# A change to a kernel

A Trainium2 kernel in raw Bass. Each change is traced through the code before it is run; then its result is given, and at the end why.

## The inputs

From the reference program:

~~~python
D_MODEL = 1024
BATCH = 1
SEQ = 256
DEPTH = 1
C_CONV = D_MODEL
K_CONV = 31
HEAD_DIM = 64
N_HEADS = D_MODEL // HEAD_DIM
N_KV_HEADS = N_HEADS // 8
GROUP = N_HEADS // N_KV_HEADS
WINDOW = 128
Q_BLOCK = 128
N_EXPERTS = 32
TOP_K = 4
D_FF = D_MODEL
SWIGLU_LIMIT = 7.0
SWIGLU_ALPHA = 1.702
MOE_BLOCK = 128
EPS = 1e-5
N_GLU = 2 * C_CONV
N_Q = N_HEADS * HEAD_DIM
N_KV = N_KV_HEADS * HEAD_DIM
N_GATE = 2 * D_MODEL
N_IN = N_GLU + N_Q + 2 * N_KV + N_GATE
kernel_name = "hybrid_conformer_swa_sink_alibi_moe"
_drawn_inputs = setup_inputs
def setup_inputs(seed: int = 0) -> dict:
    key = jax.random.key(seed)
    ks = jax.random.split(key, 26)
    f = jnp.float32
    nrm = lambda k, shape, s: jax.random.normal(k, shape, f) * s
    D, F, E = D_MODEL, D_FF, N_EXPERTS
    return {
        "x": nrm(ks[0], (BATCH, SEQ, D), 1.0),
        "g_mix": 1.0 + nrm(ks[1], (D,), 0.05),
        "w_in": nrm(ks[2], (D, N_IN), D ** -0.5),
        "b_in": nrm(ks[3], (N_IN,), 0.02),
        "conv_w": nrm(ks[4], (K_CONV, C_CONV), K_CONV ** -0.5),
        "conv_b": nrm(ks[5], (C_CONV,), 0.02),
        "conv_ln_g": 1.0 + nrm(ks[6], (C_CONV,), 0.05),
        "conv_ln_b": nrm(ks[7], (C_CONV,), 0.02),
        "w_conv_out": nrm(ks[8], (C_CONV, D), C_CONV ** -0.5),
        "b_conv_out": nrm(ks[9], (D,), 0.02),
        "attn_sinks": nrm(ks[10], (N_HEADS,), 0.5),
        "w_attn_out": nrm(ks[11], (N_Q, D), N_Q ** -0.5),
        "b_attn_out": nrm(ks[12], (D,), 0.02),
        "w_out": nrm(ks[13], (D, D), D ** -0.5),
        "g_ffn": 1.0 + nrm(ks[14], (D,), 0.05),
        "w_router": nrm(ks[15], (D, E), D ** -0.5),
        "b_router": nrm(ks[16], (E,), 0.01),
        "w_gate": nrm(ks[17], (E, D, F), D ** -0.5),
        "b_gate": nrm(ks[18], (E, F), 0.02),
        "w_up": nrm(ks[19], (E, D, F), D ** -0.5),
        "b_up": nrm(ks[20], (E, F), 0.02),
        "w_down": nrm(ks[21], (E, F, D), F ** -0.5),
        "b_down": nrm(ks[22], (E, D), 0.02),
        "g_final": 1.0 + nrm(ks[23], (D,), 0.05),
    }
def setup_inputs(seed=0):
    import zlib
    import numpy as np
    out = dict(_drawn_inputs(seed))
    spreads = {}
    factors = {'conv_ln_b': 3.074, 'b_gate': 6.501, 'b_up': 8.0, 'b_down': 6.139}
    for name, (base, spread) in spreads.items():
        noise = np.random.default_rng([zlib.crc32(name.encode()), seed]).standard_normal(out[name].shape)
        drawn = base * np.exp(spread * noise) if base else spread * noise
        out[name] = __import__('jax').numpy.asarray(drawn.astype(out[name].dtype))
    for name, factor in factors.items():
        out[name] = (out[name] * factor).astype(out[name].dtype)
    return out
~~~

## The kernel

This version passes the check below. Parts that the changes do not touch are left out, as marked.

~~~python
import concourse.bass as bass
from concourse import mybir
from contextlib import ExitStack
P = 128
D = 1024
T = 256
TT = T // P
C = D // P
KTAPS = 31
HD = 64
NH = 16
NE = 32
TOPK = 4
CAP = 64
# ... lines 15 to 24 left out
PIECE = 2048
COLS = PIECE // C
KPP = PIECE // D
N_GLU, N_Q, N_KV = 2 * D, D, 2 * 2 * HD
GLU_COLS = [off + COLS * i for i in range(D // COLS) for off in (0, D)]
IN_COLS = GLU_COLS + [N_GLU + COLS * i for i in range((N_Q + N_KV + 2 * D) // COLS)]
NZ = len(IN_COLS)
N_GLUP = len(GLU_COLS)
N_QP = N_Q // COLS
KV_PIECE = N_GLUP + N_QP
GATE0 = KV_PIECE + 1
NO = D // COLS
NW = D // (P * KPP)
CONV0 = NZ
ATTN0 = NZ + NO
WOUT0 = NZ + 2 * NO
FRONT = WOUT0 + NW
# ... lines 42 to 48 left out
VEC = {}
_row = 0
for _name, _n in (("g_mix", D), ("b_in", N_GLU + N_Q + N_KV + 2 * D), ("conv_b", D), ("conv_ln_g", D),
                  ("conv_ln_b", D), ("b_conv_out", D), ("b_attn_out", D), ("g_ffn", D)):
# ... lines 53 to 58 stand in the diff
    ACT = mybir.ActivationFunctionType
    X = mybir.AxisListType.X
    ctx = ExitStack()
    with ctx:
        def sb(name, shape, dt=f32):
            return ctx.enter_context(nc.sbuf_tensor(name, shape, dt))
        def sem(name):
            return ctx.enter_context(nc.semaphore(name))
# ... lines 67 to 74 left out
        def part(off, *dims):
# ... lines 76 to 82 left out
        hT = part(HT0, C, T)
        u = part(U0, C, KTAPS - 1 + T)
        qT = part(QT0, C, T)
# ... lines 86 to 92 stand in the diff
        sc = attn[:, 0:6 * 4 * P].rearrange("p (b j s) -> p b j s", b=2, j=4)
        pt = attn[:, 6 * 4 * P:].rearrange("p (k s) -> p k s", k=3)
        vrows = attn[0:VROWS, 0:P]
        cw = attn[:, P:P + C * KTAPS].rearrange("p (c k) -> p c k", c=C)
        sigb = sb("glu_sigmoid", [P, 2, 2, T])
        vecs = sb("vectors", [P, VROWS])
        gfours = sb("g_ffn_by_fours", [P, C])
# ... lines 100 to 106 stand in the diff
        ndist = sb("minus_distance", [P, 2 * P])
        iota = sb("slot_iota", [P, 2, CAP])
        sinks = sb("sinks", [P, NH])
        brt = sb("b_router", [P, NE])
# ... lines 111 to 116 stand in the diff
        sneg = sb("softmax_minus_max", [P, 2, 2, 4])
        ssum = sb("softmax_sum", [P, 2, 2, 4])
        ssnk = sb("softmax_sink", [P, 2, 2, 4])
        sinks8 = sb("sinks_over_scale", [P, NH])
        m8 = sb("top8", [P, TT, 8])
        quota = sb("router_small", [P, 4, TT])
        member_h = sb("member_bf16", [P, TT, NE], bf16)
# ... lines 124 to 141 left out
        cen = cv
# ... lines 143 to 146 left out
        hfT = cv
        rt = over(kpad, 0, 6 * TT, NE).rearrange("p (k t) e -> p k t e", k=6)
        wT = vT[0:NE, :]
        logits, member, cnt, flag = (over(kpad, 384, TT, NE), over(kpad, 448, TT, NE), over(kpad, 512, NE),
                                     over(kpad, 544, PASSES - 1, NE))
# ... lines 152 to 161 left out
        bsel = over(cv, 1664, CAP)
        bdown = glu_work
# ... lines 164 to 170 stand in the diff
        pos, blockno, eids, zero96, enum = (over(kpad, 96, 96), over(kpad, 192, EXTRA), over(kpad, 208, EXTRA),
                                            over(kpad, 224, 96), over(kpad, 320, NE))
# ... lines 173 to 179 stand in the diff
        bgu_loaded, bdown_loaded, gfin_loaded, out_stored = sem("bgu_loaded"), sem("bdown_loaded"), sem("gfin_loaded"), sem("out_stored")
        moe_full = [sem(f"moe_full{i}") for i in range(MSLOTS)]
# ... lines 182 to 194 stand in the diff
        dve = sem("dve_step")
        vecs_out, cw_out, xh_ready, hT_ready, v_out = sem("vecs_out"), sem("cw_out"), sem("xh_ready"), sem("hT_ready"), sem("v_out")
# ... lines 197 to 204 stand in the diff
                                                                sem("weights_ready"), sem("wT_out"))
        le_exp, rstd_ready, cnt_out = sem("le_exp"), sem("rstd_ready"), sem("cnt_out")
        n_ready, ov_ready, ov_step = sem("n_ready"), sem("ov_ready"), sem("ov_step")
        sel_ready, gathered, xg_out, xT_done, xT_ready = sem("sel_ready"), sem("gathered"), sem("xg_out"), sem("xT_done"), sem("xT_ready")
        selw_ready, swT_done, swT_out = sem("selw_ready"), sem("swT_done"), sem("swT_out")
        gmin_ready, sig_ready, act_steps, act_ready = sem("gmin_ready"), sem("sig_ready"), sem("act_steps"), sem("act_ready")
        actT_done, actT_out, yb_out = sem("actT_done"), sem("actT_out"), sem("yb_out")
        y_done, gain_on, ysum_ready, ysum_ready2 = sem("y_done"), sem("gain_on"), sem("ysum_ready"), sem("ysum_ready2")
        def vec(name, c, rows=slice(0, P)):
# ... lines 214 to 216 left out
        def by_rows(n):
            return ring[:, n % SLOTS, :].rearrange("p (k n) -> p k n", k=KPP)
        def in_rows(flat):
            return flat.rearrange("q (i p k) -> q i p k", p=P, k=EROWS)
        def by_fours(flat):
            return flat.rearrange("q (i k p) -> q i p k", p=P, k=EROWS)
# ... lines 223 to 234 left out
        block = ctx.enter_context(nc.Block())
        @block.sync
# ... lines 237 to 245 stand in the diff
                sp.dma_start(dst, src).then_inc(slot_full[n % SLOTS], 16)
            w_in = t_in["w_in"].rearrange("(c p) n -> p c n", p=P)
# ... lines 248 to 305 left out
        def _(pool):
            own = [0]
            def step(ins):
                own[0] += 1
                ins.then_inc(consts, 1)
                pool.wait_ge(consts, own[0])
            step(pool.memset(ident[:], 0.0))
            step(pool.affine_select(out=ident[:], in_=ident[:], compare_op=ALU.not_equal, fill=1.0, base=0,
                                    pattern=[[-1, P]], channel_multiplier=1))
# ... lines 315 to 321 stand in the diff
            pool.dma_start(gfours[:].rearrange("p (i k) -> p i k", k=EROWS),
                           t_in["g_ffn"].rearrange("(i p k) -> p i k", p=P, k=EROWS)).then_inc(gfours_loaded, 16)
# ... lines 324 to 346 left out
            for i in range(N_GLUP // 2):
                pool.wait_ge(z_out, 2 * i + 2)
                pool.tensor_tensor(u[:, 2 * i:2 * i + 2, KTAPS - 1:], u[:, 2 * i:2 * i + 2, KTAPS - 1:],
                                   sigb[:, i % 2], ALU.mult).then_inc(u_ready, 1)
            pool.wait_ge(cwT, 1)
            pool.dma_start(bgate, t_in["b_gate"]).then_inc(bgu_loaded, 16)
            pool.dma_start(bup, t_in["b_up"]).then_inc(bgu_loaded, 16)
            pool.wait_ge(silu_ready, 1)
            pool.dma_start(bdown[0:NE, :], t_in["b_down"]).then_inc(bdown_loaded, 16)
            pool.wait_ge(bdown_used, 1)
# ... lines 357 to 370 stand in the diff
                    last = act.activation(dst[j], bank[n % 3][:, j * T:(j + 1) * T], func,
                                          bias=vec("b_in", IN_COLS[n] // P + j))
                return last.then_inc(z_out, 1)
            for i in range(N_GLUP // 2):
# ... lines 375 to 377 left out
                act.wait_ge(piece_done, 2 * i + 2)
                for j in range(2):
                    last = act.activation(sigb[:, i % 2, j, :], bank[(2 * i + 1) % 3][:, j * T:(j + 1) * T], ACT.Sigmoid,
                                          bias=vec("b_in", IN_COLS[2 * i + 1] // P + j))
# ... lines 382 to 398 stand in the diff
                if q >= 1:
                    act.wait_ge(pv_done, q)
                for k in range(3):
                    act.wait_ge(pt_done, 3 * q + k + 1)
                    act.activation(pt[:, k, :], bank[6 + k % 2][:], ACT.Copy).then_inc(pt_out, 1)
            def attention_out(q):
                act.wait_ge(pv_done, q + 1)
                for n in range(TT):
                    last = act.activation(oT[:, 2 * q:2 * q + 2, n * P:(n + 1) * P],
                                          bank[6 + n][:, 0:T].rearrange("p (c s) -> p c s", c=2), ACT.Copy)
                last.then_inc(ot_out, 1)
            def exponentials(q):
                act.wait_ge(s_masked, q + 1)
                for j in range(4):
                    for n, (lo, hi) in enumerate(((0, P), (P, 3 * P))):
                        act.activation(sc[:, q % 2, j, lo:hi], sc[:, q % 2, j, lo:hi], ACT.Exp, scale=SCALE,
                                       bias=sneg[:, q % 2, n, j:j + 1], accum_out=ssum[:, q % 2, n, j:j + 1])
                act.activation(ssnk[:, q % 2], ssnk[:, q % 2], ACT.Exp).then_inc(exps, 1)
            for i in range(4):
# ... lines 418 to 456 stand in the diff
                act.wait_ge(gathered, k + 1)
                act.activation(xg, G[:], ACT.Copy).then_inc(xg_out, 1)
            def moe_block(b, then_gather=True):
                act.wait_ge(gmin_ready, b + 1)
                act.activation(sig, gmin, ACT.Sigmoid, scale=ALPHA).then_inc(sig_ready, 1)
# ... lines 462 to 476 left out
            with act.If(NE < n_blocks):
                copy_xg(NE)
                with act.Fori(NE, NBLK) as b:
# ... lines 480 to 486 stand in the diff
            for t in range(TT):
                act.wait_ge(y_done, t + 1)
                for h in range(2):
                    if h == 1:
                        act.wait_ge(gain_on, 2 * t + 1)
                    act.activation((gmin, hidden)[h], Y[t][h][:], ACT.Square, accum_out=ss[:, 2 + h, t:t + 1]).then_inc(squares, 1)
# ... lines 493 to 495 left out
                act.activation(std[:, 0, t:t + 1], ss[:, 2, t:t + 1], ACT.Sqrt, scale=1.0 / D,
                               bias=eps[:, 0:1]).then_inc(stds, 1)
            half_scaled(TT - 1)
        @block.vector
        def _(dv):
            own = [0]
            def step(ins):
                own[0] += 1
                ins.then_inc(dve, 1)
                dv.wait_ge(dve, own[0])
            def normed_x(t):
                dv.wait_ge(stds, t + 1)
                step(dv.reciprocal(rstd[:, 0, t:t + 1], std[:, 0, t:t + 1]))
# ... lines 509 to 516 stand in the diff
                for i in range(2):
                    dv.wait_ge(xTp, 2 * t + i + 1)
                    dv.tensor_tensor(hT[:, 4 * i:4 * i + 4, t * P:(t + 1) * P],
# ... lines 520 to 533 stand in the diff
                    for j in range(2):
                        src = u[:, bass.ds(2 * i + j, 1), k:k + T].rearrange("p a t -> p (a t)")
                        dst = cv[:, bass.ds(2 * i + j, 1), :].rearrange("p a t -> p (a t)")
# ... lines 537 to 544 left out
            def mask_and_max(q):
                heads = slice(4 * q, 4 * q + 4)
                dv.wait_ge(s_done, q + 1)
                if q == 0:
                    dv.wait_ge(consts, 10)
                if q >= 2:
                    dv.wait_ge(pt_done, 3 * (q - 1))
                for j in range(4):
                    slope = SLOPES[4 * q + j] / SCALE
# ... lines 554 to 560 stand in the diff
                snk = sinks8[:, heads].unsqueeze(1).to_broadcast([P, 2, 4])
# ... lines 562 to 564 left out
                dv.tensor_tensor(ssnk[:, q % 2], sneg[:, q % 2], snk, ALU.add).then_inc(s_masked, 1)
            def divide(q):
                dv.wait_ge(exps, q + 1)
                step(dv.tensor_tensor(ssum[:, q % 2], ssum[:, q % 2], ssnk[:, q % 2], ALU.add))
                step(dv.reciprocal(ssum[:, q % 2], ssum[:, q % 2]))
                for n, (lo, hi) in enumerate(((0, P), (P, 3 * P))):
                    last = dv.tensor_tensor(sc[:, q % 2, :, lo:hi], sc[:, q % 2, :, lo:hi],
                                            ssum[:, q % 2, n, :].unsqueeze(2).to_broadcast([P, 4, hi - lo]), ALU.mult)
                last.then_inc(p_ready, 1)
            def out_piece(k, i):
                n = (CONV0, ATTN0)[k] + i
                dv.wait_ge(piece_done, n + 1)
                dv.wait_ge(gates_on, 1)
                for j in range(2):
                    c = 2 * i + j
                    last = dv.scalar_tensor_tensor(gates[:, k * C + c, :], bank[n % 3][:, j * T:(j + 1) * T],
                                                   vec(("b_conv_out", "b_attn_out")[k], c), gates[:, k * C + c, :],
                                                   ALU.add, ALU.mult)
                last.then_inc(y_out, 1)
# ... lines 584 to 586 left out
                def step(ins):
                    own[0] += 1
                    ins.then_inc(ov_step, 1)
                    dv.wait_ge(ov_step, own[0])
# ... lines 591 to 621 left out
            dv.wait_ge(vtr, 1)
# ... lines 623 to 639 stand in the diff
            for c in range(C):
                last = dv.tensor_scalar(cen[:, c, :], cen[:, c, :], vec("conv_ln_g", c), vec("conv_ln_b", c), ALU.mult, ALU.add)
# ... lines 642 to 651 stand in the diff
                dv.wait_ge(y_out, NO + i + 1)
# ... lines 653 to 698 stand in the diff
                                         member, ALU.add, ALU.mult))
# ... lines 700 to 758 left out
            for t in range(TT):
# ... lines 760 to 773 stand in the diff
        def _(pe):
            pe.wait_ge(consts, 2)
            def to_columns(src, t, banks, ready, done):
                pe.wait_ge(ready, t + 1)
                for i in range(2):
                    for j in range(4):
                        c = 4 * i + j
# ... lines 781 to 795 stand in the diff
                    if m < NZ:
                        pe.wait_ge(z_out, m + 1)
# ... lines 798 to 829 stand in the diff
                        last = pe.transpose(bank[6 + k % 2][:, j * P:(j + 1) * P],
                                            sc[:, q % 2, j, k * P:(k + 1) * P], ident[:])
                    last.then_inc(pt_done, 1)
            def attend(q):
                pe.wait_ge(pt_out, 3 * q + 3)
                kv = slice(q // 2 * HD, (q // 2 + 1) * HD)
                for dst, keys, k, start, stop in ((6, 0, 0, True, True), (7, 0, 1, True, False), (7, 1, 2, False, True)):
                    for par in range(2):
                        probs = pt[:, k, :].rearrange("p (c two s) -> p c two s", c=2, two=2)[:, :, par, :]
                        last = pe.matmul(bank[dst][par * HD:(par + 1) * HD, 0:T], v[:, keys, kv], probs,
                                         start=start, stop=stop)
                last.then_inc(pv_done, 1)
            def sum_over_partitions(k, masked, done):
# ... lines 843 to 852 stand in the diff
            scores(0)
            for i in range(1, 5):
# ... lines 855 to 933 stand in the diff
                    for h in range(2):
# ... lines 935 to 1048 left out
~~~

## The check

Each version is built for the chip and then run in the instruction-level simulator with its race detector on. The run must end, and the outputs must be finite and agree with the reference within bounds. A version can fail by a data race, a semaphore race, a deadlock, NaN or inf, wrong values, a read of memory that it has not written, or a refusal by the build. The simulator fills memory that was never written with NaN and refuses most reads of bytes that still belong to an earlier tile.

## Change 1, to the kernel above

~~~diff
--- before.py
+++ after.py
@@ -53,6 +53,7 @@
     VEC[_name] = (_row, _n // P)
     _row += _n // P
 VROWS = _row
+NEW_PARTS = ([(0, 512), (512, 1024)], [(0, 512), (512, 768), (768, 1024)])
 def build(nc, t_in, out):
     f32, bf16, i32 = mybir.dt.float32, mybir.dt.bfloat16, mybir.dt.int32
     ALU = mybir.AluOpType
@@ -86,7 +87,7 @@
         gates = part(GATES0_, 2 * C, T)
         xh = sb("x_normed", [P, TT, D])
         cv = sb("conv_out", [P, C, T])
-        kpad = sb("kT_zero_padded", [P, 4, T])
+        kpad = sb("kT_twice", [P, 4, T])
         vT = sb("vT", [P, T])
         v = sb("v_tok", [P, TT, P])
         attn = part(ATTN0_, ATTN_LEN)
@@ -100,7 +101,6 @@
         rows_d = sb("conv_w_rows_then_biases", [2 * NE, D])
         cwrows = rows_d[0:KTAPS, :]
         ident = sb("ident", [P, P])
-        ident4 = sb("four_idents", [P, NE])
         ones = sb("ones", [P, P])
         ones_h = sb("ones_bf16", [P, P], bf16)
         before = sb("strictly_before", [P, P], bf16)
@@ -111,6 +111,7 @@
         wrt = sb("w_router", [P, C, NE])
         eps = sb("eps", [P, 1])
         ss = sb("sums_of_squares", [P, 4, TT])
+        ss_new = sb("sums_of_squares_by_parts", [P, TT, 3])
         std = sb("stds", [P, 2, TT])
         rstd = sb("rstds", [P, 2, TT])
         smax = sb("softmax_max", [P, 2, 4])
@@ -164,7 +165,6 @@
         bgate, bup = rows_d[0:NE, :], rows_d[NE:2 * NE, :]
         gfin = glu_work
         ysum = xh
-        logit_parts = over(kpad, 640, TT, P)
         tab = over(gates, 0, EXTRA, (PASSES - 1) * NE)
         tab2 = over(gates, 1536, EXTRA, (PASSES - 1) * NE)
         rel = over(kpad, 0, PASSES - 1, NE)
@@ -173,7 +173,9 @@
         bank = [ctx.enter_context(nc.psum_tensor(f"bank{i}", [P, 512], f32)) for i in range(8)]
         Y = [[bank[2 * t + h] for h in range(2)] for t in range(TT)]
         A, B, G, DN = bank[4], bank[5], bank[6], bank[7]
-        ROUTER_BANKS = ((0, 1), (2, 7))
+        RESIDUAL_BANKS = ((3, 4), (5, 6, 7))
+        ROUTER_BANKS = ((0, 1), (2, 0, 1))
+        LOGITS = [bank[4][:, 128 + t * NE:128 + (t + 1) * NE] for t in range(TT)]
         x_loaded = [sem(f"x_loaded{t}") for t in range(TT)]
         vecs_loaded, small_loaded, k_swapped = sem("vecs_loaded"), sem("small_loaded"), sem("k_swapped")
         gfours_loaded = sem("gfours_loaded")
@@ -182,13 +184,14 @@
         further_full = [sem(f"further_full{i}") for i in range(MPE)]
         slot_full = [sem(f"slot_full{i}") for i in range(SLOTS)]
         piece_done = sem("piece_done")
-        consts = sem("consts")
+        squares_new, ss_sum, stds_new, rstd_new = sem("squares_new"), sem("ss_sum"), sem("stds_new"), sem("rstd_new")
+        consts, gmix_loaded, cw_loaded, s_upper = sem("consts"), sem("gmix_loaded"), sem("cw_loaded"), sem("s_upper")
         u_zero, u_ready = sem("u_zero"), sem("u_ready")
         squares, squares_dve, stds = sem("squares"), sem("squares_dve"), sem("stds")
         z_out, gates_on = sem("z_out"), sem("gates_on")
         ln_sq, ln_std, ln_sig = sem("ln_sq"), sem("ln_std"), sem("ln_sig")
         exps, pt_out, ot_out = sem("exps"), sem("pt_out"), sem("ot_out")
-        vecsT, cwT, xTp = sem("vecsT"), sem("cwT"), sem("xTp")
+        gmixT, vecsT, cwT, xTp = sem("gmixT"), sem("vecsT"), sem("cwT"), sem("xTp")
         vtr, s_done, pt_done, pv_done, ln_mean, ln_var = (sem("vtr"), sem("s_done"), sem("pt_done"), sem("pv_done"),
                                                           sem("ln_mean"), sem("ln_var"))
         hfT_done, logit_done, rank_done = sem("hfT_done"), sem("logit_done"), sem("rank_done")
@@ -197,8 +200,8 @@
         taps = sem("taps")
         s_masked, p_ready = sem("s_masked"), sem("p_ready")
         ln_cen, ln_z, silu_ready, sums_ready = sem("ln_cen"), sem("ln_z"), sem("silu_ready"), sem("sums_ready")
-        residual_done, k_zeroed = sem("residual_done"), sem("k_zeroed")
-        mean_out, ident4_ready, parts_done, parts_out = sem("mean_out"), sem("ident4_ready"), sem("parts_done"), sem("parts_out")
+        residual_done = sem("residual_done")
+        mean_out = sem("mean_out")
         logits_out, x_added, bdown_used = sem("logits_out"), sem("x_added"), sem("bdown_used")
         y_out, mixed_ready, xnew_ready = sem("y_out"), sem("mixed_ready"), sem("xnew_ready")
         hfT_ready, le_ready, member_ready, weights_ready, wT_out = (sem("hfT_ready"), sem("le_ready"), sem("member_ready"),
@@ -237,9 +240,7 @@
         def _(sp):
             for t in range(TT):
                 sp.dma_start(x[:, t, :], t_in["x"][0, t * P:(t + 1) * P, :]).then_inc(x_loaded[t], 16)
-            for name, (row, n) in VEC.items():
-                sp.dma_start(vrows[row:row + n, :], t_in[name].rearrange("(c p) -> c p", p=P)).then_inc(vecs_loaded, 16)
-            sp.dma_start(cwrows, t_in["conv_w"]).then_inc(vecs_loaded, 16)
+            sp.dma_start(vrows[0:C, :], t_in["g_mix"].rearrange("(c p) -> c p", p=P)).then_inc(gmix_loaded, 16)
             def fetch(n, dst, src):
                 if n >= SLOTS:
                     sp.wait_ge(piece_done, n - SLOTS + 1)
@@ -315,7 +316,6 @@
             step(pool.memset(eps[:], EPS))
             assert own[0] == 3
             pool.memset(u[:, :, 0:KTAPS - 1], 0.0).then_inc(u_zero, 1)
-            pool.memset(kpad[:], 0.0).then_inc(k_zeroed, 1)
             pool.dma_start(sinks[:], t_in["attn_sinks"].partition_broadcast(P)).then_inc(small_loaded, 16)
             pool.dma_start(brt[:], t_in["b_router"].partition_broadcast(P)).then_inc(small_loaded, 16)
             pool.dma_start(wrt[:], t_in["w_router"].rearrange("(c p) e -> p c e", p=P)).then_inc(small_loaded, 16)
@@ -357,14 +357,22 @@
             pool.dma_start(gfin, t_in["g_final"].partition_broadcast(P)).then_inc(gfin_loaded, 16)
         @block.scalar
         def _(act):
+            act.preload_act_table(ACT.Sqrt)
+            def load_vec(name):
+                row, n = VEC[name]
+                act.dma_start(vrows[row:row + n, :], t_in[name].rearrange("(c p) -> c p", p=P)).then_inc(vecs_loaded, 16)
+            for name in ("b_in", "conv_b", "conv_ln_g", "conv_ln_b"):
+                load_vec(name)
             act.wait_ge(consts, 3)
-            act.preload_act_table(ACT.Sqrt)
             for t in range(TT):
                 act.wait_ge(x_loaded[t], 16)
                 act.activation(xh[:, t, :], x[:, t, :], ACT.Square, accum_out=ss[:, 0, t:t + 1]).then_inc(squares, 1)
                 act.wait_ge(squares, t + 1)
                 act.activation(std[:, 0, t:t + 1], ss[:, 0, t:t + 1], ACT.Sqrt, scale=1.0 / D, bias=eps[:, 0:1]).then_inc(stds, 1)
-            act.wait_ge(vecs_out, 1)
+            for name in ("b_conv_out", "b_attn_out", "g_ffn"):
+                load_vec(name)
+            act.dma_start(cwrows, t_in["conv_w"]).then_inc(cw_loaded, 16)
+            act.wait_ge(vecs_out, 2)
             def evacuate(n, dst, func=ACT.Identity):
                 act.wait_ge(piece_done, n + 1)
                 for j in range(2):
@@ -382,17 +390,16 @@
                 last.then_inc(z_out, 1)
             for i in range(N_QP):
                 evacuate(N_GLUP + i, [qT[:, 2 * i + j, :] for j in range(2)])
-            act.wait_ge(k_zeroed, 1)
             act.wait_ge(piece_done, KV_PIECE + 1)
             for g in range(2):
                 rows = slice(g * HD, (g + 1) * HD)
-                act.activation(kpad[rows, 3 * g, :], bank[KV_PIECE % 3][rows, 0:T], ACT.Identity,
+                act.activation(kpad[rows, g, :], bank[KV_PIECE % 3][rows, 0:T], ACT.Identity,
                                bias=vec("b_in", IN_COLS[KV_PIECE] // P, rows))
             act.activation(vT[:], bank[KV_PIECE % 3][:, T:2 * T], ACT.Identity,
                            bias=vec("b_in", IN_COLS[KV_PIECE] // P + 1)).then_inc(z_out, 1)
             act.wait_ge(z_out, KV_PIECE + 1)
             for g in range(2):
-                act.dma_start(kpad[(1 - g) * HD:(2 - g) * HD, g + 1, :], kpad[g * HD:(g + 1) * HD, 3 * g, :]).then_inc(k_swapped, 16)
+                act.dma_start(kpad[(1 - g) * HD:(2 - g) * HD, g, :], kpad[g * HD:(g + 1) * HD, g, :]).then_inc(k_swapped, 16)
             def gate_piece(i):
                 evacuate(GATE0 + i, [gates[:, 2 * i + j, :] for j in range(2)])
             def transposed_probs(q):
@@ -418,39 +425,46 @@
                 gate_piece(i)
             exponentials(0)
             gate_piece(4)
-            transposed_probs(0)
             act.wait_ge(ln_cen, 1)
             act.wait_ge(u_ready, N_GLUP // 2)
             act.activation(sq, cen[:], ACT.Square).then_inc(ln_sq, 1)
+            gate_piece(5)
+            transposed_probs(0)
             exponentials(1)
-            gate_piece(5)
-            attention_out(0)
-            transposed_probs(1)
-            exponentials(2)
             gate_piece(6)
             act.wait_ge(ln_var, 1)
             act.activation(ln_stds, bank[3][:, 0:T], ACT.Sqrt, scale=1.0 / D, bias=eps[:, 0:1]).then_inc(ln_std, 1)
-            attention_out(1)
-            transposed_probs(2)
+            attention_out(0)
+            transposed_probs(1)
+            act.preload_act_table(ACT.Sigmoid)
             act.wait_ge(ln_z, 1)
             act.activation(sq, cen[:], ACT.Sigmoid).then_inc(ln_sig, 1)
             gate_piece(7)
-            attention_out(2)
+            attention_out(1)
+            exponentials(2)
             act.wait_ge(z_out, NZ)
             act.activation(gates[:], gates[:], ACT.Sigmoid).then_inc(gates_on, 1)
+            transposed_probs(2)
             exponentials(3)
+            attention_out(2)
             transposed_probs(3)
             attention_out(3)
             act.preload_act_table(ACT.Sqrt)
+            def new_x_squares(t):
+                for k, (lo, hi) in enumerate(NEW_PARTS[t]):
+                    act.wait_ge(xnew_ready, len(NEW_PARTS[0]) * t + k + 1)
+                    act.activation(xh[:, t, lo:hi], x[:, t, lo:hi], ACT.Square,
+                                   accum_out=ss_new[:, t, k:k + 1]).then_inc(squares_new, 1)
+                act.wait_ge(ss_sum, t + 1)
+                act.activation(std[:, 1, t:t + 1], ss[:, 1, t:t + 1], ACT.Sqrt, scale=1.0 / D,
+                               bias=eps[:, 0:1]).then_inc(stds_new, 1)
+            def new_x_normed(t):
+                act.wait_ge(rstd_new, t + 1)
+                act.activation(by_fours(xh[:, t, :]), in_rows(x[:, t, :]), ACT.Copy, scale=rstd[:, 1, t:t + 1]).then_inc(xh_ready, 1)
             for t in range(TT):
-                act.wait_ge(xnew_ready, t + 1)
-                act.activation(xh[:, t, :], x[:, t, :], ACT.Square, accum_out=ss[:, 1, t:t + 1]).then_inc(squares, 1)
-            act.wait_ge(squares, 2 * TT)
-            act.activation(std[:, 1, :], ss[:, 1, :], ACT.Sqrt, scale=1.0 / D, bias=eps[:, 0:1]).then_inc(stds, 1)
+                new_x_squares(t)
+                new_x_normed(t)
             act.preload_act_table(ACT.Exp)
-            act.wait_ge(rstd_ready, 1)
-            for t in range(TT):
-                act.activation(by_fours(xh[:, t, :]), in_rows(x[:, t, :]), ACT.Copy, scale=rstd[:, 1, t:t + 1]).then_inc(xh_ready, 1)
             act.wait_ge(le_ready, 1)
             act.activation(rt[:, 4], rt[:, 4], ACT.Exp).then_inc(le_exp, 1)
             def copy_xg(k):
@@ -480,7 +494,7 @@
                     with act.If(b < n_blocks):
                         moe_block(b)
             def half_scaled(t):
-                act.wait_ge(rstd_ready, 2 + t)
+                act.wait_ge(rstd_ready, 1 + t)
                 act.wait_ge(gain_on, 2 * t + 1)
                 act.activation(ysum[:, t, 512:], ysum[:, t, 512:], ACT.Copy, scale=rstd[:, 0, t:t + 1]).then_inc(ysum_ready2, 1)
             act.preload_act_table(ACT.Sqrt)
@@ -509,8 +523,8 @@
                 dv.tensor_scalar(xh[:, t, :], x[:, t, :], rstd[:, 0, t:t + 1], None, ALU.mult).then_inc(xh_ready, 1)
             normed_x(0)
             normed_x(1)
-            dv.wait_ge(vecsT, 1)
-            dv.tensor_copy(vecs[:], bank[6][:, 0:VROWS]).then_inc(vecs_out, 1)
+            dv.wait_ge(gmixT, 1)
+            dv.tensor_copy(vecs[:, 0:C], bank[6][:, 0:C]).then_inc(vecs_out, 1)
             dv.wait_ge(vecs_out, 1)
             g0 = VEC["g_mix"][0]
             for t in range(TT):
@@ -520,14 +534,15 @@
                                      bank[2 * t + i][:].rearrange("p (c s) -> p c s", c=4),
                                      vecs[:, g0 + 4 * i:g0 + 4 * i + 4].unsqueeze(2).to_broadcast([P, 4, P]),
                                      ALU.mult).then_inc(hT_ready, 1)
-            dv.wait_ge(consts, 2)
-            dv.reduce_sum(ident4[:], ident[:].rearrange("p (g e) -> p e g", e=NE), axis=X).then_inc(ident4_ready, 1)
+            dv.wait_ge(vecsT, 1)
+            dv.tensor_copy(vecs[:, C:], bank[6][:, C:VROWS]).then_inc(vecs_out, 1)
             cb = VEC["conv_b"][0]
             dv.wait_ge(cwT, 1)
             dv.tensor_copy(cw, bank[7][:, 0:C * KTAPS].rearrange("p (c k) -> p c k", c=C)).then_inc(cw_out, 1)
             dv.wait_ge(small_loaded, 48)
             step(dv.tensor_scalar(sinks8[:], sinks[:], 1.0 / SCALE, None, ALU.mult))
             dv.wait_ge(cw_out, 1)
+            dv.wait_ge(vecs_out, 2)
             with dv.Fori(0, C // 2) as i:
                 dv.wait_ge(u_ready, i + 1)
                 for k in range(KTAPS):
@@ -554,7 +569,7 @@
                     dv.scalar_tensor_tensor(sc[:, q % 2, j, 0:P], ndist[:, P:2 * P], slope,
                                             bank[3][:, j * P:(j + 1) * P], ALU.mult, ALU.add)
                     last = dv.scalar_tensor_tensor(sc[:, q % 2, j, P:3 * P], ndist[:], slope,
-                                                   bank[4 + j // 2][:, (j % 2) * T:(j % 2 + 1) * T], ALU.mult, ALU.add)
+                                                   bank[4 + j % 2][:, (j // 2) * T:(j // 2 + 1) * T], ALU.mult, ALU.add)
                 step(last)
                 dv.reduce_max(smax[:, 0, :], sc[:, q % 2, :, 0:P], axis=X)
                 step(dv.reduce_max(smax[:, 1, :], sc[:, q % 2, :, P:3 * P], axis=X))
@@ -623,17 +638,15 @@
             dv.tensor_copy(v[:], bank[6][:, 0:T].rearrange("p (t c) -> p t c", t=TT)).then_inc(v_out, 1)
             mask_and_max(0)
             dv.reduce_sum(ln_sums, cv[:].rearrange("p c t -> p t c"), axis=X).then_inc(sums_ready, 1)
-            divide(0)
             dv.wait_ge(ln_mean, 1)
             dv.tensor_scalar(ln_means, bank[3][:, 0:T], 1.0 / D, None, ALU.mult).then_inc(mean_out, 1)
             dv.wait_ge(mean_out, 1)
             dv.tensor_tensor(cen[:], cv[:], ln_means.unsqueeze(1).to_broadcast([P, C, T]), ALU.subtract).then_inc(ln_cen, 1)
-            mask_and_max(1)
+            divide(0)
             dv.wait_ge(ln_sq, 1)
             dv.reduce_sum(ln_sums, sq.rearrange("p c t -> p t c"), axis=X).then_inc(sums_ready, 1)
+            mask_and_max(1)
             divide(1)
-            mask_and_max(2)
-            divide(2)
             dv.wait_ge(ln_std, 1)
             step(dv.reciprocal(ln_rstds, ln_stds))
             step(dv.tensor_tensor(cen[:], cen[:], ln_rstds.unsqueeze(1).to_broadcast([P, C, T]), ALU.mult))
@@ -642,10 +655,13 @@
             last.then_inc(ln_z, 1)
             dv.wait_ge(ln_sig, 1)
             dv.tensor_tensor(cen[:], cen[:], sq, ALU.mult).then_inc(silu_ready, 1)
+            mask_and_max(2)
+            divide(2)
             mask_and_max(3)
             out_piece(0, 0)
+            out_piece(0, 1)
             divide(3)
-            for i in range(1, NO):
+            for i in range(2, NO):
                 out_piece(0, i)
             for i in range(NO):
                 out_piece(1, i)
@@ -653,46 +669,58 @@
                 dv.tensor_tensor(gates[:, C + 2 * i:C + 2 * i + 2, :], gates[:, 2 * i:2 * i + 2, :],
                                  gates[:, C + 2 * i:C + 2 * i + 2, :], ALU.add).then_inc(mixed_ready, 1)
             g1 = VEC["g_ffn"][0]
-            for t in range(TT):
-                for h in range(2):
-                    if t == 0 or h == 0:
-                        dv.wait_ge(residual_done, t + 1)
-                    else:
-                        dv.wait_ge(piece_done, FRONT)
-                    last = dv.tensor_tensor(x[:, t, h * 512:(h + 1) * 512], x[:, t, h * 512:(h + 1) * 512],
-                                            bank[3 + 2 * t + h][:], ALU.add)
-                last.then_inc(xnew_ready, 1)
-                for i in range(2):
-                    dv.wait_ge(hfT_done, 2 * t + i + 1)
-                    dv.tensor_tensor(hfT[:, 4 * i:4 * i + 4, t * P:(t + 1) * P],
-                                     bank[ROUTER_BANKS[t][i]][:].rearrange("p (c s) -> p c s", c=4),
-                                     vecs[:, g1 + 4 * i:g1 + 4 * i + 4].unsqueeze(2).to_broadcast([P, 4, P]),
-                                     ALU.mult).then_inc(hfT_ready, 1)
-                dv.wait_ge(parts_done, t + 1)
-                dv.tensor_copy(logit_parts[:, t, :], bank[3][:, t * P:(t + 1) * P]).then_inc(parts_out, 1)
-            dv.wait_ge(stds, TT + 1)
-            dv.reciprocal(rstd[:, 1, :], std[:, 1, :]).then_inc(rstd_ready, 1)
-            dv.wait_ge(rstd_ready, 1)
-            L, gt, eq, cum, le, tmp = logits, rt[:, 0], rt[:, 1], rt[:, 2], rt[:, 4], rt[:, 5]
-            dv.wait_ge(logit_done, TT)
-            for t in range(TT):
-                last = dv.scalar_tensor_tensor(L[:, t, :], bank[3][:, T + t * NE:T + (t + 1) * NE], rstd[:, 1, t:t + 1],
-                                               brt[:], ALU.mult, ALU.add)
-            last.then_inc(logits_out, 1)
-            dv.wait_ge(logits_out, 1)
-            dv.max(m8[:, 0, :], L[:, 0, :])
-            step(dv.max(m8[:, 1, :], L[:, 1, :]))
-            dv.tensor_tensor(le, L, m8[:, :, 0:1].to_broadcast([P, TT, NE]), ALU.subtract).then_inc(le_ready, 1)
-            fourth = m8[:, :, TOPK - 1:TOPK].to_broadcast([P, TT, NE])
-            dv.tensor_tensor(eq, L, fourth, ALU.is_equal)
-            step(dv.tensor_tensor(gt, L, fourth, ALU.is_gt))
-            for t in range(TT):
+            gt, eq, cum, le, tmp = rt[:, 0], rt[:, 1], rt[:, 2], rt[:, 4], rt[:, 5]
+            def add_residual(t, k):
+                lo, hi = NEW_PARTS[t][k]
+                if (t, k) == (TT - 1, len(NEW_PARTS[1]) - 1):
+                    dv.wait_ge(piece_done, FRONT)
+                else:
+                    dv.wait_ge(residual_done, len(NEW_PARTS[0]) * t + k + 1)
+                dv.tensor_tensor(x[:, t, lo:hi], x[:, t, lo:hi], bank[RESIDUAL_BANKS[t][k]][:, 0:hi - lo], ALU.add).then_inc(xnew_ready, 1)
+            def gained_columns(t, k):
+                lo, hi = NEW_PARTS[t][k]
+                n = (hi - lo) // P
+                dv.wait_ge(hfT_done, len(NEW_PARTS[0]) * t + k + 1)
+                dv.tensor_tensor(hfT[:, lo // P:lo // P + n, t * P:(t + 1) * P],
+                                 bank[ROUTER_BANKS[t][k]][:, 0:hi - lo].rearrange("p (c s) -> p c s", c=n),
+                                 vecs[:, g1 + lo // P:g1 + lo // P + n].unsqueeze(2).to_broadcast([P, n, P]),
+                                 ALU.mult).then_inc(hfT_ready, 1)
+            def new_rstd(t):
+                n = len(NEW_PARTS[t])
+                dv.wait_ge(squares_new, len(NEW_PARTS[0]) * t + n)
+                dv.reduce_sum(ss[:, 1, t:t + 1], ss_new[:, t, 0:n], axis=X).then_inc(ss_sum, 1)
+                dv.wait_ge(stds_new, t + 1)
+                dv.reciprocal(rstd[:, 1, t:t + 1], std[:, 1, t:t + 1]).then_inc(rstd_new, 1)
+            def choose(t):
+                L = logits[:, t, :]
+                dv.wait_ge(rstd_new, t + 1)
+                dv.wait_ge(logit_done, t + 1)
+                step(dv.scalar_tensor_tensor(L, LOGITS[t], rstd[:, 1, t:t + 1], brt[:], ALU.mult, ALU.add))
+                step(dv.max(m8[:, t, :], L))
+                fourth = m8[:, t, TOPK - 1:TOPK]
+                dv.tensor_scalar(eq[:, t, :], L, fourth, None, ALU.is_equal)
+                step(dv.tensor_scalar(gt[:, t, :], L, fourth, None, ALU.is_gt))
                 step(dv.tensor_tensor_scan(cum[:, t, :], eq[:, t, :], eq[:, t, :], 0.0, ALU.add, ALU.max))
-            step(dv.reduce_sum(quota[:, 0, :], gt, axis=X))
-            step(dv.tensor_tensor(cum, cum, quota[:, 0, :].unsqueeze(2).to_broadcast([P, TT, NE]), ALU.add))
-            step(dv.scalar_tensor_tensor(tmp, cum, float(TOPK), eq, ALU.is_le, ALU.mult))
+                step(dv.reduce_sum(quota[:, 0, t:t + 1], gt[:, t, :], axis=X))
+                step(dv.tensor_scalar(cum[:, t, :], cum[:, t, :], quota[:, 0, t:t + 1], None, ALU.add))
+                step(dv.scalar_tensor_tensor(tmp[:, t, :], cum[:, t, :], float(TOPK), eq[:, t, :], ALU.is_le, ALU.mult))
+                dv.tensor_tensor(member_h[:, t, :], gt[:, t, :], tmp[:, t, :], ALU.add).then_inc(member_ready, 1)
+            for k in range(2):
+                add_residual(0, k)
+            new_rstd(0)
+            for k in range(2):
+                gained_columns(0, k)
+            choose(0)
+            add_residual(1, 0)
+            add_residual(1, 1)
+            gained_columns(1, 0)
+            add_residual(1, 2)
+            gained_columns(1, 1)
+            gained_columns(1, 2)
+            new_rstd(1)
+            choose(1)
             step(dv.tensor_tensor(member, gt, tmp, ALU.add))
-            dv.tensor_copy(member_h[:], member).then_inc(member_ready, 1)
+            dv.tensor_tensor(le, logits, m8[:, :, 0:1].to_broadcast([P, TT, NE]), ALU.subtract).then_inc(le_ready, 1)
             dv.wait_ge(consts, 18)
             dv.wait_ge(rank_done, 1)
             step(dv.scalar_tensor_tensor(rank[:, :, 0:NE], bank[4][:, 0:TT * NE].rearrange("p (t e) -> p t e", t=TT), 1.0,
@@ -760,14 +788,14 @@
                 dv.wait_ge(y_done, t + 1)
                 for h in (1, 0):
                     if h == 0:
-                        dv.wait_ge(squares, 2 * TT + 2 * t + 1)
+                        dv.wait_ge(squares, TT + 2 * t + 1)
                     cols = slice(h * 512, (h + 1) * 512)
                     dv.tensor_tensor(ysum[:, t, cols], Y[t][h][:], gfin[:, cols], ALU.mult).then_inc(gain_on, 1)
-                dv.wait_ge(squares, 2 * TT + 2 * t + 2)
+                dv.wait_ge(squares, TT + 2 * t + 2)
                 dv.tensor_tensor(ss[:, 2, t:t + 1], ss[:, 2, t:t + 1], ss[:, 3, t:t + 1], ALU.add).then_inc(squares_dve, 1)
-                dv.wait_ge(stds, TT + 2 + t)
+                dv.wait_ge(stds, TT + 1 + t)
                 dv.reciprocal(rstd[:, 0, t:t + 1], std[:, 0, t:t + 1]).then_inc(rstd_ready, 1)
-                dv.wait_ge(rstd_ready, 2 + t)
+                dv.wait_ge(rstd_ready, 1 + t)
                 dv.wait_ge(gain_on, 2 * t + 2)
                 dv.tensor_scalar(ysum[:, t, 0:512], ysum[:, t, 0:512], rstd[:, 0, t:t + 1], None, ALU.mult).then_inc(ysum_ready, 1)
         @block.tensor
@@ -781,15 +809,20 @@
                         last = pe.transpose(bank[banks[i]][:, j * P:(j + 1) * P], src[:, t, c * P:(c + 1) * P], ident[:])
                     last.then_inc(done, 1)
             to_columns(xh, 0, (0, 1), xh_ready, xTp)
-            pe.wait_ge(vecs_loaded, 16 * (len(VEC) + 1))
-            pe.transpose(bank[6][:, 0:VROWS], vrows, ident[0:VROWS, 0:VROWS]).then_inc(vecsT, 1)
+            pe.wait_ge(gmix_loaded, 16)
+            pe.transpose(bank[6][:, 0:C], vrows[0:C, :], ident[0:C, 0:C]).then_inc(gmixT, 1)
             to_columns(xh, 1, (2, 3), xh_ready, xTp)
-            for c in range(C):
-                last = pe.transpose(bank[7][:, c * KTAPS:(c + 1) * KTAPS], cwrows[:, c * P:(c + 1) * P],
-                                    ident[0:KTAPS, 0:KTAPS])
-            last.then_inc(cwT, 1)
             pe.wait_ge(hT_ready, 4)
-            def project(n, src):
+            def vectors_and_taps():
+                pe.wait_ge(vecs_loaded, 16 * (len(VEC) - 1))
+                pe.wait_ge(vecs_out, 1)
+                pe.transpose(bank[6][:, 0:VROWS], vrows, ident[0:VROWS, 0:VROWS]).then_inc(vecsT, 1)
+                pe.wait_ge(cw_loaded, 16)
+                for c in range(C):
+                    last = pe.transpose(bank[7][:, c * KTAPS:(c + 1) * KTAPS], cwrows[:, c * P:(c + 1) * P],
+                                        ident[0:KTAPS, 0:KTAPS])
+                last.then_inc(cwT, 1)
+            def project(n, src, halves=(0, 1)):
                 arrived(pe, n)
                 if n >= 3:
                     m = n - 3
@@ -798,32 +831,36 @@
                     else:
                         pe.wait_ge(y_out, m - NZ + 1)
                 w = by_cols(n)
-                for j in range(2):
+                for j in halves:
                     for c in range(C):
                         last = pe.matmul(bank[n % 3][:, j * T:(j + 1) * T], w[:, c, j * P:(j + 1) * P], src[:, c, :],
                                          start=(c == 0), stop=(c == C - 1))
-                last.then_inc(piece_done, 1)
+                if halves[-1] == 1:
+                    last.then_inc(piece_done, 1)
             def scores(q):
                 if q == 0:
                     pe.wait_ge(k_swapped, 32)
                 else:
                     pe.wait_ge(s_masked, q)
-                for n in (1, 0):
-                    keys = slice(0, (n + 1) * P)
-                    if n == 0 and q == 1:
-                        pe.wait_ge(mean_out, 1)
-                    if n == 0 and q == 3:
-                        pe.wait_ge(ln_std, 1)
-                    for j in range(2):
-                        dst = bank[3][:, j * T:(j + 1) * T] if n == 0 else bank[4 + j][:]
-                        last = pe.matmul(dst, qT[:, 2 * q + j, n * P:(n + 1) * P],
-                                         kpad[:, q // 2 * 2:q // 2 * 2 + 2, keys], start=True, stop=True)
+                if q == 1:
+                    pe.wait_ge(mean_out, 1)
+                if q == 2:
+                    pe.wait_ge(ln_std, 1)
+                for r, n, j in ((0, 1, 0), (1, 0, 0), (1, 0, 1), (0, 1, 1), (1, 1, 0), (0, 0, 0), (1, 1, 1), (0, 0, 1)):
+                    rows = slice(r * HD, (r + 1) * HD)
+                    if (r, n, j) == (0, 0, 0):
+                        pe.wait_ge(s_upper, q + 1)
+                    dst = bank[4 + r][:, j * T:(j + 1) * T] if n == 1 else bank[3][:, (2 * j + r) * P:(2 * j + r + 1) * P]
+                    last = pe.matmul(dst, qT[rows, 2 * q + j, n * P:(n + 1) * P], kpad[rows, q // 2, 0:(n + 1) * P],
+                                     start=True, stop=True)
+                    if (r, n, j) == (1, 0, 1):
+                        last.then_inc(s_upper, 1)
                 last.then_inc(s_done, 1)
-            def turn_probs(q):
+            def turn_probs(q, parts=(0, 1, 2)):
                 pe.wait_ge(p_ready, q + 1)
                 if q >= 1:
                     pe.wait_ge(ot_out, q)
-                for k in range(3):
+                for k in parts:
                     if k == 2:
                         pe.wait_ge(pt_out, 3 * q + 1)
                     for j in range(4):
@@ -843,10 +880,12 @@
                 pe.wait_ge(sums_ready, k + 1)
                 pe.wait_ge(s_masked, masked)
                 pe.matmul(bank[3][:, 0:T], ones[:], ln_sums, start=True, stop=True).then_inc(done, 1)
-            for n in range(GATE0 + 1):
+            project(0, hT)
+            vectors_and_taps()
+            for n in range(1, GATE0 + 1):
                 project(n, hT)
             pe.wait_ge(z_out, GATE0)
-            pe.wait_ge(vecs_out, 1)
+            pe.wait_ge(vecs_out, 2)
             for t in range(TT):
                 last = pe.transpose(bank[6][:, t * P:(t + 1) * P], vT[:, t * P:(t + 1) * P], ident[:])
             last.then_inc(vtr, 1)
@@ -855,79 +894,91 @@
                 project(GATE0 + i, hT)
             sum_over_partitions(0, 1, ln_mean)
             scores(1)
+            project(GATE0 + 5, hT)
             pe.wait_ge(cw_out, 1)
             pe.wait_ge(v_out, 1)
             turn_probs(0)
-            project(GATE0 + 5, hT)
+            project(GATE0 + 6, hT)
+            sum_over_partitions(1, 2, ln_var)
             attend(0)
+            turn_probs(1, (0, 1))
             scores(2)
-            turn_probs(1)
-            project(GATE0 + 6, hT)
-            sum_over_partitions(1, 3, ln_var)
+            turn_probs(1, (2,))
+            project(GATE0 + 7, hT)
             attend(1)
-            scores(3)
-            turn_probs(2)
-            project(GATE0 + 7, hT)
-            attend(2)
             pe.wait_ge(silu_ready, 1)
             project(CONV0, cen)
+            scores(3)
             project(CONV0 + 1, cen)
+            turn_probs(2)
+            project(CONV0 + 2, cen, (0,))
+            attend(2)
+            project(CONV0 + 2, cen, (1,))
             turn_probs(3)
-            project(CONV0 + 2, cen)
+            project(CONV0 + 3, cen, (0,))
             attend(3)
-            project(CONV0 + 3, cen)
+            project(CONV0 + 3, cen, (1,))
             pe.wait_ge(ot_out, 4)
             for i in range(NO):
                 project(ATTN0 + i, oT)
-            def residual(t, i):
+            def residual(t, i, part):
                 arrived(pe, WOUT0 + i)
                 pe.wait_ge(mixed_ready, i + 1)
-                for h in range(2):
-                    for k in range(KPP):
-                        last = pe.matmul(bank[3 + 2 * t + h][:], gates[:, C + 2 * i + k, t * P:(t + 1) * P],
-                                         by_rows(WOUT0 + i)[:, k, h * 512:(h + 1) * 512],
-                                         start=(i == 0 and k == 0), stop=(i == NW - 1 and k == KPP - 1))
-                    if t == 1 and h == 0 and i == NW - 1:
-                        last.then_inc(residual_done, 1)
+                lo, hi = NEW_PARTS[t][part]
+                for k in range(KPP):
+                    last = pe.matmul(bank[RESIDUAL_BANKS[t][part]][:, 0:hi - lo], gates[:, C + 2 * i + k, t * P:(t + 1) * P],
+                                     by_rows(WOUT0 + i)[:, k, lo:hi],
+                                     start=(i == 0 and k == 0), stop=(i == NW - 1 and k == KPP - 1))
                 return last
-            def router_logits(t):
-                pe.wait_ge(hfT_ready, 2 * t + 2)
-                for c in range(C):
-                    rows = slice(c % 4 * NE, (c % 4 + 1) * NE)
-                    last = pe.matmul(bank[3][rows, t * P:(t + 1) * P], wrt[:, c, :], hfT[:, c, t * P:(t + 1) * P],
-                                     start=(c < 4), stop=(c >= 4))
-                last.then_inc(parts_done, 1)
-            def sum_of_parts(t):
-                pe.wait_ge(parts_out, t + 1)
-                pe.wait_ge(ident4_ready, 1)
-                pe.matmul(bank[3][:, T + t * NE:T + (t + 1) * NE], logit_parts[:, t, :], ident4[:],
-                          start=True, stop=True).then_inc(logit_done, 1)
+            def new_columns(t, k):
+                lo, hi = NEW_PARTS[t][k]
+                pe.wait_ge(xnew_ready, len(NEW_PARTS[0]) * t + k + 1)
+                for c in range(lo // P, hi // P):
+                    last = pe.transpose(bank[ROUTER_BANKS[t][k]][:, c * P - lo:(c + 1) * P - lo], x[:, t, c * P:(c + 1) * P],
+                                        ident[:])
+                last.then_inc(hfT_done, 1)
+            def router_logits(t, k):
+                lo, hi = NEW_PARTS[t][k]
+                pe.wait_ge(hfT_ready, len(NEW_PARTS[0]) * t + k + 1)
+                for c in range(lo // P, hi // P):
+                    last = pe.matmul(LOGITS[t], hfT[:, c, t * P:(t + 1) * P], wrt[:, c, :], start=(c == 0), stop=(c == C - 1))
+                if hi == D:
+                    last.then_inc(logit_done, 1)
             def add_x(t, h):
                 return pe.matmul(Y[t][h][:], ident[:], x[:, t, h * 512:(h + 1) * 512], start=True, stop=False)
             for i in range(NW):
-                last = residual(0, i)
-            last.then_inc(residual_done, 1)
-            for i in range(NW):
-                last = residual(1, i)
+                for k in range(2):
+                    last = residual(0, i, k)
+                    if i == NW - 1:
+                        last.then_inc(residual_done, 1)
+            for i in range(NW - 1):
+                for k in range(3):
+                    last = residual(1, i, k)
                 last.then_inc(piece_done, 1)
-                if i == 1:
-                    to_columns(x, 0, ROUTER_BANKS[0], xnew_ready, hfT_done)
-                if i == 2:
-                    router_logits(0)
-            sum_of_parts(0)
-            to_columns(x, 1, ROUTER_BANKS[1], xnew_ready, hfT_done)
-            router_logits(1)
-            sum_of_parts(1)
-            for t, h in ((0, 0), (0, 1), (1, 0)):
-                add_x(t, h)
-            pe.wait_ge(logits_out, 1)
-            add_x(1, 1).then_inc(x_added, 1)
-            pe.wait_ge(member_ready, 1)
+                for k in range(2):
+                    if i == 0:
+                        new_columns(0, k)
+                    if i == 1:
+                        router_logits(0, k)
+            residual(1, NW - 1, 0).then_inc(residual_done, 1)
+            residual(1, NW - 1, 1).then_inc(residual_done, 1)
+            new_columns(1, 0)
+            residual(1, NW - 1, 2).then_inc(piece_done, 1)
+            router_logits(1, 0)
+            new_columns(1, 1)
+            new_columns(1, 2)
+            add_x(1, 1)
+            router_logits(1, 1)
+            router_logits(1, 2)
+            add_x(1, 0)
+            add_x(0, 0)
+            pe.wait_ge(member_ready, 2)
             pe.matmul(bank[4][:, 0:NE], before[:], member_h[:, 0, :], start=True, stop=True)
             pe.matmul(bank[4][:, NE:2 * NE], ones_h[:], member_h[:, 0, :], start=True, stop=False)
             pe.matmul(bank[4][:, NE:2 * NE], before[:], member_h[:, 1, :], start=False, stop=True)
             pe.matmul(bank[4][:, 2 * NE:3 * NE], ones_h[:], member_h[:, 0, :], start=True, stop=False)
             pe.matmul(bank[4][:, 2 * NE:3 * NE], ones_h[:], member_h[:, 1, :], start=False, stop=True).then_inc(rank_done, 1)
+            add_x(0, 1).then_inc(x_added, 1)
             def gather(k):
                 pe.wait_ge(sel_ready, k + 1)
                 for t in range(TT):
~~~

### Trace

1. The hunks, in order:
   - `NEW_PARTS` is added. `kpad` is no longer zeroed and uses slots 0 and 1. `ident4` and `logit_parts` are removed and `ss_new` is added.
   - `RESIDUAL_BANKS`, `ROUTER_BANKS` and `LOGITS` (bank 4, columns 128..191) are set. Eight semaphores are added and four removed.
   - SP loads only `g_mix`. ACT loads the seven other vectors and `conv_w`.
   - `vecs_out` now counts to 2. The ACT, DVE and PE attention/LN orders change.
   - Scores become 64-row matmuls. Residual, router and top-4 go by parts. The `squares`, `stds` and `rstd_ready` counts are renumbered, and `member_ready` counts to 2.

2. Vectors.
   - VEC has 8 names, so `vecs_loaded` gets 4+3 = 7 increments of 16, or 112. PE waits for `16 * (len(VEC) - 1)` = 112.
   - The full transpose also reads rows 0..7, which `gmix_loaded` 16 covers earlier on PE.
   - VROWS is 8+42+48 = 98. Bank 6 columns 0..7 go to `vecs[:, 0:C]`, and PE waits `vecs_out` 1 before rewriting bank 6. DVE copies `vecs[:, C:]` after `vecsT`.
   - ACT waits `vecs_out` 2, DVE waits it before the taps, and PE waits it before the vT transpose in bank 6.
   - `conv_w` has `cw_loaded`. The later DMA into `rows_d` waits `cwT`.
   - Could this cycle? ACT issues its last loads after two squares that need only x and consts. PE reaches `vectors_and_taps` after project(0), which needs `hT_ready` 4, produced before DVE's `vecsT` wait. No cycle.

3. `kpad` without the memset: is an unwritten byte read?
   - ACT writes rows g*64.. of slot g. The DMA fills the other 64 rows of slot g, and `k_swapped` 32 covers both DMAs. Scores read `kpad[rows, q // 2, ...]`, slots 0 and 1 only.
   - The overlays (`rt` 0..383, `logits` 384..447, `member`) are written by `choose` before their printed reads. `cnt` and `flag` at 512 and above are filled in omitted lines. Rows 0..63 of slot 2 held keys in the old code, so there they cannot have relied on zeros.

4. Scores.
   - Head 4q+2j+r sits in `qT` chunk 2q+j at rows r*64. Output for n=1 goes to bank 4+r at j*T, and DVE reads `bank[4 + j % 2]` at (j//2)*T, which agrees. For n=0, columns (2j+r)*P agree with j*P. Both operands start at partition 0 or 64.
   - Different row tiles may not write one PSUM bank together, as the Trainium skill's page "PSUM — Partial Sum Buffer" states. Bank 4 gets only r=0 and bank 5 only r=1.
   - Bank 3 gets (1,0,0), (1,0,1), then (0,0,0), (0,0,1). The third waits `s_upper` q+1, raised on the completion of (1,0,1). That closes it.
   - Bank 3 is also the LN bank: q=1 waits `mean_out`, q=2 waits `ln_std`, and q=3 waits `s_masked` 3.

5. Attention order: does a cycle arise?
   - PE runs scores(1), +5, turn(0). Turn(0) k=2 needs `pt_out` 1. ACT reaches it after gate 5, whose project precedes turn(0).
   - `sum_over_partitions(1, 2)` needs `s_masked` 2. DVE gives it after `ln_sq`, which needs only `ln_cen`.
   - Turn(1) needs `p_ready` 2 and `ot_out` 1. ACT runs exp(1), gate 6, `ln_std`, attention_out(0), with `ln_var` and `pv_done` 1 already issued.
   - Scores(2) falls between turn(1) parts. `s_masked` 2 is already present, and part 2 needs `pt_out` 4, from `pt_done` 4.
   - `silu_ready` needs `ln_sig`, and ACT has what it needs. Scores(3) needs mask(2), which needs `s_done` 3 and `pt_done` 3.
   - Turn(3) needs divide(3), which follows out_piece(0,1). That needs CONV0+1, issued before turn(2), and `gates_on`, issued before transposed_probs(2). CONV0+3 needs `y_out` 1. No cycle.

6. Buffers under that order.
   - mask(3) rewrites `sc[1]` after `pt_done` 6. It rewrites `sneg[1]` after divide(1) saw `exps` 2.
   - Banks 6 and 7 are guarded by `ot_out` q before turn and `pt_out` 3q+3 before attend.
   - `silu_ready` now comes before mask(2), and the pool's `bdown` DMA follows it. Whether `glu_work` touches anything still live lies in omitted lines. `sq`, the buffer silu frees, has had its last printed read.
   - Split projects keep each half a complete group, and the second half only clears bits under a finished one.

7. Residual by parts.
   - `NW`=4. `residual_done` goes 1, 2 for t=0 and 3, 4 for t=1. `add_residual(1, k)` waits 2+k+1 = 3, 4, and the last waits `piece_done` FRONT. `piece_done` gets 3+1 = 4 there, as `FRONT` needs.
   - Could a PE write meet a DVE read? While bank 3 is read PE writes bank 4. While 4 is read PE writes 5..7, and 5, 6 and 7 are each read after their own last write.

8. Bank 4 now holds part (0,1) and then the logits.
   - The first `router_logits(0, 0)` follows `new_columns(0, 1)`, which waits `xnew_ready` 2, so DVE's read is over.
   - Does `router_logits(1, 0)` meet DVE in `choose(0)`? It waits `hfT_ready` 3, incremented by `gained_columns(1, 0)`, which follows choose(0) and its `step` waits.
   - The rank matmuls wait `member_ready` 2, after choose(1). `start=True` clears bits, and finished logits need none. Between c=3 and c=4 of each logits group no other start hits bank 4: only banks 0, 1 and 3 intervene for t=1.

9. Banks 0..3.
   - `new_columns(1, 1)` rewrites bank 0 after `hfT_ready` 1, and (1,2) rewrites bank 1 after 2.
   - `add_x(1, 1)` uses bank 3 after `xnew_ready` 5. `add_x(1, 0)` uses bank 2 after `hfT_ready` 3, `add_x(0, 0)` bank 0 after 4, and `add_x(0, 1)` bank 1 after 5.
   - `hfT_done` runs 1..5, matching 2t+k+1.

10. Norm and selection.
    - `squares_new` reaches 2, then 5. `ss_sum`, `stds_new` and `rstd_new` run 1, 2. ACT and DVE alternate without a cycle, because the squares that `new_rstd(1)` waits for need `xnew_ready` 5 and `rstd_new` 1, both raised earlier on DVE.
    - Each reduce reads only the written 2 or 3 columns of `ss_new`.
    - In `choose`, every dependent pair is separated by `step`, and `eq` completes before `gt` on the same queue. `member` and `le` come after both tiles. One PSUM tensor input is legal.

11. Final counts. `squares` starts from 2 instead of 4, so DVE waits 2+2t+1 and 2+2t+2. `stds` is TT+1+t, `rstd_ready` 1+t, `xh_ready` still 4. Omitted lines waiting on `xnew_ready`, `rstd_ready` or `logits_out` cannot be checked.

12. No fault follows from the printed lines. The riskiest new access is the two row tiles in bank 3, closed by `pe.wait_ge(s_upper, q + 1)`. Next is the reuse of bank 4 for logits, closed by the `xnew_ready` 2 and `hfT_ready` 3 waits. The forecast is a pass, with residual risk in the omitted overlays and waits.

Verdict before the run: it passes the check (chance of passing: 85 in 100).

### Result

The version passed the check. It also gave the right result on a Trainium2 chip.

## Why change 1 passed

A near version failed with a data race:

~~~text
PsumBankConflict: PSUM bank conflict (core 0): DVE READ(bank6) and the earlier PE WRITE(bank6) both use PSUM bank 6, partitions 0-31, and nothing orders them: the earlier instruction is PE instruction #651 and engine DVE is only synchronized with PE instructions through #646.
Prior Instruction I-3241 :  PE Matmult wait:S[mixed_ready]>=4 out=[dt.float32@bank6_set+256:[[512, 128], [1, 256]]] in=[dt.float32@arena_set+17152:[[43760, 128], [1, 256]], dt.float32@arena_set+43376:[[43760, 128], [1, 128]]] start_tensor_calc=False stop_tensor_calc=False tile_size=(128, 128) tile_position=(0, 0) 
[cut]
~~~

From that version to this one (the hunks that bear on the fault; one other is left out):

~~~diff
--- before.py
+++ after.py
@@ -174,5 +174,6 @@
         Y = [[bank[2 * t + h] for h in range(2)] for t in range(TT)]
         A, B, G, DN = bank[4], bank[5], bank[6], bank[7]
-        ROUTER_BANKS = ((0, 1), (2, 7))
+        RESIDUAL_BANKS = ((3, 4), (5, 6, 7))
+        ROUTER_BANKS = ((0, 1), (2, 0, 1))
         LOGITS = [bank[4][:, 128 + t * NE:128 + (t + 1) * NE] for t in range(TT)]
         x_loaded = [sem(f"x_loaded{t}") for t in range(TT)]
@@ -676,6 +677,5 @@
                 else:
                     dv.wait_ge(residual_done, len(NEW_PARTS[0]) * t + k + 1)
-                dv.tensor_tensor(x[:, t, lo:hi], x[:, t, lo:hi], bank[3 + 2 * t + lo // 512][:, lo % 512:lo % 512 + hi - lo],
-                                 ALU.add).then_inc(xnew_ready, 1)
+                dv.tensor_tensor(x[:, t, lo:hi], x[:, t, lo:hi], bank[RESIDUAL_BANKS[t][k]][:, 0:hi - lo], ALU.add).then_inc(xnew_ready, 1)
             def gained_columns(t, k):
                 lo, hi = NEW_PARTS[t][k]
@@ -683,5 +683,5 @@
                 dv.wait_ge(hfT_done, len(NEW_PARTS[0]) * t + k + 1)
                 dv.tensor_tensor(hfT[:, lo // P:lo // P + n, t * P:(t + 1) * P],
-                                 bank[ROUTER_BANKS[t][lo // 512]][:, lo % 512:lo % 512 + hi - lo].rearrange("p (c s) -> p c s", c=n),
+                                 bank[ROUTER_BANKS[t][k]][:, 0:hi - lo].rearrange("p (c s) -> p c s", c=n),
                                  vecs[:, g1 + lo // P:g1 + lo // P + n].unsqueeze(2).to_broadcast([P, n, P]),
                                  ALU.mult).then_inc(hfT_ready, 1)
@@ -922,15 +922,12 @@
             for i in range(NO):
                 project(ATTN0 + i, oT)
-            def residual(t, i, lo=0, hi=D):
+            def residual(t, i, part):
                 arrived(pe, WOUT0 + i)
                 pe.wait_ge(mixed_ready, i + 1)
-                for h in range(lo // 512, (hi + 511) // 512):
-                    a, b = max(lo, 512 * h), min(hi, 512 * h + 512)
-                    for k in range(KPP):
-                        last = pe.matmul(bank[3 + 2 * t + h][:, a - 512 * h:b - 512 * h], gates[:, C + 2 * i + k, t * P:(t + 1) * P],
-                                         by_rows(WOUT0 + i)[:, k, a:b],
-                                         start=(i == 0 and k == 0), stop=(i == NW - 1 and k == KPP - 1))
-                    if t == 0 and i == NW - 1:
-                        last.then_inc(residual_done, 1)
+                lo, hi = NEW_PARTS[t][part]
+                for k in range(KPP):
+                    last = pe.matmul(bank[RESIDUAL_BANKS[t][part]][:, 0:hi - lo], gates[:, C + 2 * i + k, t * P:(t + 1) * P],
+                                     by_rows(WOUT0 + i)[:, k, lo:hi],
+                                     start=(i == 0 and k == 0), stop=(i == NW - 1 and k == KPP - 1))
                 return last
             def new_columns(t, k):
@@ -938,5 +935,5 @@
                 pe.wait_ge(xnew_ready, len(NEW_PARTS[0]) * t + k + 1)
                 for c in range(lo // P, hi // P):
-                    last = pe.transpose(bank[ROUTER_BANKS[t][c // 4]][:, c % 4 * P:(c % 4 + 1) * P], x[:, t, c * P:(c + 1) * P],
+                    last = pe.transpose(bank[ROUTER_BANKS[t][k]][:, c * P - lo:(c + 1) * P - lo], x[:, t, c * P:(c + 1) * P],
                                         ident[:])
                 last.then_inc(hfT_done, 1)
@@ -959,16 +961,16 @@
                     if i == 1:
                         router_logits(0, k)
-            residual(1, NW - 1, *NEW_PARTS[1][0]).then_inc(residual_done, 1)
-            residual(1, NW - 1, *NEW_PARTS[1][1]).then_inc(residual_done, 1)
+            residual(1, NW - 1, 0).then_inc(residual_done, 1)
+            residual(1, NW - 1, 1).then_inc(residual_done, 1)
             new_columns(1, 0)
-            residual(1, NW - 1, *NEW_PARTS[1][2]).then_inc(piece_done, 1)
+            residual(1, NW - 1, 2).then_inc(piece_done, 1)
             router_logits(1, 0)
             new_columns(1, 1)
             new_columns(1, 2)
-            add_x(0, 0)
+            add_x(1, 1)
             router_logits(1, 1)
             router_logits(1, 2)
-            add_x(0, 1)
             add_x(1, 0)
+            add_x(0, 0)
             pe.wait_ge(member_ready, 2)
             pe.matmul(bank[4][:, 0:NE], before[:], member_h[:, 0, :], start=True, stop=True)
@@ -977,5 +979,5 @@
             pe.matmul(bank[4][:, 2 * NE:3 * NE], ones_h[:], member_h[:, 0, :], start=True, stop=False)
             pe.matmul(bank[4][:, 2 * NE:3 * NE], ones_h[:], member_h[:, 1, :], start=False, stop=True).then_inc(rank_done, 1)
-            add_x(1, 1).then_inc(x_added, 1)
+            add_x(0, 1).then_inc(x_added, 1)
             def gather(k):
                 pe.wait_ge(sel_ready, k + 1)
~~~

The last residual pass of tile 1 is the riskiest place: DVE adds one part to `x` while PE still writes the next. `NEW_PARTS[1]` splits columns 512 to 1023 in two, and `residual_done` 4 releases the first half only. In the near version `bank[3 + 2 * t + h]` put both halves in bank 6, at columns 0 to 255 and 256 to 511.

The message names the PE matmul writing `bank6_set+256`, 256 columns, with `mixed_ready>=4`. That is i = 3 of part 2. DVE was synchronized through PE #646. Four transposes of `new_columns(1, 0)` stand between the last matmul of part 1 and the first of part 2, so #646 is that last matmul of part 1, which raises `residual_done` to 4. The DVE read of bank 6 is therefore `add_residual(1, 1)`, which waited only for that matmul. Disjoint columns do not help. The rule, from the message and from the Trainium skill's page "PSUM — Partial Sum Buffer", is that two engines must be ordered per bank and 32-partition quadrant.

Here `RESIDUAL_BANKS = ((3, 4), (5, 6, 7))` gives part 2 bank 7, so PE writes bank 7 while DVE reads bank 6. Bank 7 was the second router bank of tile 1, hence `ROUTER_BANKS = ((0, 1), (2, 0, 1))`. Banks 0 and 1 are free again once `router_logits(0, 0)` and `router_logits(0, 1)` have waited `hfT_ready` 1 and 2. `add_x` is reordered so that each bank is refilled after its last DVE read.

The trace in hindsight. The forecast was right. Step 7 decided it: banks 5, 6 and 7 are each read after their own last write. Steps 8 and 9 closed the reuse of banks 4 and 0 to 3. Two details are false, and neither touches the verdict. Step 3 says that `choose` writes all the overlays, but `member` and `le` (`rt[:, 4]`) are written after `choose(1)`, as step 10 says. Step 5 says that `ln_sq` needs only `ln_cen`, but ACT also waits `u_ready` there, which the pool had to finish before the taps could. The counts hold on recount: 7 × 16 = 112, VROWS 8 + 42 + 48 = 98, `squares_new` 2 then 5, `piece_done` 4.

Step 12 ranked the row tiles in bank 3 as riskiest and put the split residual in no ranked place, though the near version broke there. Step 3 on `cnt` and `flag`, step 6 on `glu_work` and step 11 on omitted waits rested on left-out lines. The pass settles those for the simulator, and the chip run gave the right result.

To carry over. When an accumulation is split so that one engine can read a finished part early, check that the part still being written lies in a different PSUM bank, then follow whatever that bank held before.
